# A change to a kernel

A Trainium2 kernel in raw Bass. Each change is traced through the code before it is run; then its result is given, and at the end why.

## The inputs

From the reference program:

~~~python
D_MODEL = 1024
BATCH = 1
SEQ = 512
DEPTH = 2
CHUNK = 64
N_META = 16
D_FF = 2816
N_BRANCH = 3
BRANCH_W = 512
RW_HEADS = 8
RW_HEAD = 64
RW_LORA_W = 64
RW_LORA_A = 64
RW_LORA_G = 128
RW_COLS = 3 * BRANCH_W + RW_LORA_W + RW_LORA_A + RW_LORA_G
RW_GN_EPS = 64e-5
ML_HEADS = 4
ML_HEAD = 128
ML_CONV = 4
ML_CHUNK = 64
ML_COLS = 4 * BRANCH_W + 2 * ML_HEADS
DSA_HEADS = 8
DSA_HEAD = 64
DSA_LATENT = 128
IDX_HEADS = 8
IDX_HEAD = 64
TOPK_MAX = 256
QBLOCK = 128
DSA_COLS = BRANCH_W + DSA_LATENT + IDX_HEADS * IDX_HEAD + IDX_HEAD + IDX_HEADS
GATE_COLS = N_BRANCH * D_MODEL
N_IN = RW_COLS + ML_COLS + DSA_COLS + GATE_COLS
NORM_EPS = 1e-6
kernel_name = "hybrid_rwkv7_mlstm_dsa_macaron_encoder"
_drawn_inputs = setup_inputs
def setup_inputs(seed: int = 0) -> dict:
    key = jax.random.key(seed)
    ks = iter(jax.random.split(key, 32))
    f32 = jnp.float32
    def nrm(shape, scale):
        return jax.random.normal(next(ks), shape, f32) * scale
    return {
        "x": nrm((BATCH, SEQ, D_MODEL), 1.0),
        "meta_tokens": nrm((N_META, D_MODEL), 1.0),
        "norm_gain": 1.0 + nrm((DEPTH, 6, D_MODEL), 0.02),
        "ffn_w_in": nrm((DEPTH, 2, D_MODEL, 2 * D_FF), D_MODEL ** -0.5),
        "ffn_w_out": nrm((DEPTH, 2, D_FF, D_MODEL), D_FF ** -0.5),
        "w_in": nrm((DEPTH, D_MODEL, N_IN), D_MODEL ** -0.5),
        "rw_mu": jax.random.uniform(next(ks), (DEPTH, RW_COLS), f32),
        "rw_w0": jnp.linspace(-6.5, -1.5, BRANCH_W, dtype=f32) + nrm((DEPTH, BRANCH_W), 0.1),
        "rw_w_up": nrm((DEPTH, RW_LORA_W, BRANCH_W), RW_LORA_W ** -0.5),
        "rw_a0": nrm((DEPTH, BRANCH_W), 0.1),
        "rw_a_up": nrm((DEPTH, RW_LORA_A, BRANCH_W), RW_LORA_A ** -0.5),
        "rw_g_up": nrm((DEPTH, RW_LORA_G, BRANCH_W), RW_LORA_G ** -0.5),
        "rw_k_k": 0.85 + nrm((DEPTH, BRANCH_W), 0.02),
        "rw_k_a": 1.0 + nrm((DEPTH, BRANCH_W), 0.02),
        "rw_r_k": nrm((DEPTH, RW_HEADS, RW_HEAD), 0.1),
        "rw_gn_gain": 1.0 + nrm((DEPTH, BRANCH_W), 0.02),
        "rw_gn_bias": nrm((DEPTH, BRANCH_W), 0.02),
        "ml_conv_w": nrm((DEPTH, ML_CONV, 2 * BRANCH_W), ML_CONV ** -0.5),
        "ml_conv_b": nrm((DEPTH, 2 * BRANCH_W), 0.02),
        "ml_i_bias": nrm((DEPTH, ML_HEADS), 0.1),
        "ml_f_bias": jnp.linspace(3.0, 6.0, ML_HEADS, dtype=f32) + nrm((DEPTH, ML_HEADS), 0.1),
        "ml_norm_gain": 1.0 + nrm((DEPTH, BRANCH_W), 0.02),
        "dsa_kv_norm": 1.0 + nrm((DEPTH, DSA_LATENT), 0.02),
        "dsa_w_uk": nrm((DEPTH, DSA_HEADS, DSA_HEAD, DSA_LATENT), DSA_HEAD ** -0.5),
        "dsa_w_uv": nrm((DEPTH, DSA_HEADS, DSA_LATENT, DSA_HEAD), DSA_LATENT ** -0.5),
        "w_branch": nrm((DEPTH, N_BRANCH, BRANCH_W, D_MODEL), BRANCH_W ** -0.5),
        "w_out": nrm((DEPTH, D_MODEL, D_MODEL), D_MODEL ** -0.5),
    }
def setup_inputs(seed=0):
    import zlib
    import numpy as np
    out = dict(_drawn_inputs(seed))
    spreads = {}
    factors = {'rw_k_k': 3.073,
     'rw_gn_gain': 2.938,
     'ml_conv_b': 2.812,
     'ml_i_bias': 64.0,
     'ml_norm_gain': 2.836,
     'dsa_kv_norm': 3.766}
    for name, (base, spread) in spreads.items():
        noise = np.random.default_rng([zlib.crc32(name.encode()), seed]).standard_normal(out[name].shape)
        drawn = base * np.exp(spread * noise) if base else spread * noise
        out[name] = __import__('jax').numpy.asarray(drawn.astype(out[name].dtype))
    for name, factor in factors.items():
        out[name] = (out[name] * factor).astype(out[name].dtype)
    return out
~~~

## The kernel

This version passes the check below. Parts that the changes do not touch are left out, as marked.

~~~python
import math
from contextlib import ExitStack
import numpy as np
import concourse.bass as bass
from concourse import mybir
F32 = mybir.dt.float32
F32R = mybir.dt.float32r
ALU = mybir.AluOpType
ACT = mybir.ActivationFunctionType
AX = mybir.AxisListType.X
ds = bass.ds
P = 128
D_MODEL, SEQ, N_META, DEPTH, D_FF = 1024, 512, 16, 2, 2816
T = SEQ + N_META
H2 = T // 2
KD = D_MODEL // P
# ... lines 17 to 23 left out
N_IN = C_GATE + 3 * D_MODEL
EPS = 1e-6
# ... lines 26 to 33 left out
G_NORM, G_CONVW, G_CONVB, G_MU, G_W0, G_A0, G_KK, G_KA, G_RK, G_GG, G_GB, G_MLN, G_KVN = (
    0, 48, 80, 88, 102, 106, 110, 114, 118, 122, 126, 130, 134)
G_END = 135
T_R, T_K, T_V, T_WA, T_G = 0, 4, 8, 12, 13
T_MQ, T_MK, T_MV, T_MO = 14, 18, 22, 26
# ... lines 39 to 44 stand in the diff
    def __init__(self, t0):
        self.t0 = t0
        self.a, self.n = (2, H2) if t0 == 0 else (1, T - t0)
# ... lines 48 to 52 left out
class Chain:
    def __init__(self, eng, s):
        self.eng, self.s, self.n, self.base = eng, s, 0, 0
    def __call__(self, ins):
        self.n += 1
        ins.then_inc(self.s, 1)
# ... lines 59 to 66 left out
def build_program(nc, x, meta_tokens, norm_gain, ffn_w_in, ffn_w_out, w_in, rw_mu, rw_w0, rw_w_up,
# ... lines 68 to 71 left out
    with ctx:
# ... lines 73 to 77 left out
        def S(name):
            if name not in named:
                if len(named) == len(signals):
                    signals.append(sem(f"signal{len(signals)}"))
                named[name] = signals[len(named)]
            return named[name]
        def sb(stack, name, shape, dt=F32, side="left"):
            names[name] = names.get(name, 0) + 1
            return stack.enter_context(nc.sbuf_tensor(f"{name}_{names[name]}", shape, dt, side=side))
        PS = ctx.enter_context(nc.psum_tensor("PS", [P, 8, 512], F32))
        h = sb(ctx, "h", [P, KD, T])
        fo = sb(ctx, "fo", [P, KD, T])
        uh = sb(ctx, "u_high", [P, KD, T], F32R)
        ul = sb(ctx, "u_low", [P, KD, T], F32R)
        ssq = nc.alloc_sbuf_tensor_at("ssq", [P, 3, T], F32, offset=nc.sbuf_base - 3 * T * 4)
        ident = sb(ctx, "ident", [P, P])
        ones = sb(ctx, "ones", [P, P])
# ... lines 95 to 101 left out
        dve_own, act_own, pool_own, pe_own = sem("dve_own"), sem("act_own"), sem("pool_own"), sem("pe_own")
# ... lines 103 to 109 left out
        def exact(dst, wh, wl, xh, xl, first, final):
            nc.tensor.matmul(dst, wh, xh, start=first, stop=False)
# ... lines 112 to 121 left out
        def token_sums(src, weights, nw):
            for m in range(4):
                for j, (t0, n) in enumerate(ST_):
                    c = 4 * nw * j + nw * m
                    last = nc.tensor.matmul(PS[0:n, 0, c:c + nw], src(m)[:, t0:t0 + n], weights, start=True, stop=True)
            return last
        def token_sums_out(rq, nw, a, b, op0, op1):
            c = 4 * nw * (len(ST_) - 1)
            n = ST_[-1][1]
            nc.vector.tensor_scalar(rq[:, 0:c], PS[:, 0, 0:c], a, b, op0, op1)
            return nc.vector.tensor_scalar(rq[0:n, c:c + 4 * nw], PS[0:n, 0, c:c + 4 * nw], a, b, op0, op1)
        def token_spread(lhs, m):
# ... lines 134 to 139 stand in the diff
            return ap.rearrange("p (a n) -> p a n", a=2)
        class Params:
            def __init__(self, st):
                self.pa = sb(st, "pa", [P, P])
                self.pb = sb(st, "pb", [P, P])
            def load(self, sp, l):
# ... lines 146 to 152 left out
                for src in (rw_mu, rw_w0, rw_a0, rw_k_k, rw_k_a, None, rw_gn_gain, rw_gn_bias,
                            ml_norm_gain, dsa_kv_norm):
                    if src is None:
# ... lines 156 to 159 left out
                    n = src.shape[-1] // P
                    sp.dma_start(pb[at:at + n, :], src[ds(l, 1)].rearrange("a (k p) -> (a k) p", p=P)
# ... lines 162 to 164 left out
            def turn(self, pe, bank):
                pe.wait_ge(S("params_come"), 13 * 16)
                nc.tensor.transpose(bank[:, 0:G_MU], self.pa[0:G_MU, :], ident[0:G_MU, 0:G_MU])
                n = G_END - G_MU
                nc.tensor.transpose(bank[:, G_MU:G_END], self.pb[0:n, :], ident[0:n, 0:n]
                                    ).then_inc(S("params_turned"), 1)
            def out(self, v, bank):
                v.wait_ge(S("params_turned"), 1)
                nc.vector.tensor_copy(prm[:], bank[:, 0:G_END]).then_inc(S("params"), 1)
        def phase_start(st):
            xt = sb(st, "xt", [P, 5, D_MODEL])
            firstp = Params(st)
            with nc.Block() as block:
# ... lines 178 to 184 left out
                def _(g):
                    own = Chain(g, pool_own)
                    own(g.memset(ident[:], 0.0))
# ... lines 188 to 194 stand in the diff
                        own(g.tensor_copy(eye2[b:b + 64, :], ident[b:b + 64, b:b + 64]))
                    own(g.memset(pairmask[:], 1.0))
                    for b in (0, 64):
# ... lines 198 to 205 left out
                    for kind, (value, step, base) in enumerate(
# ... lines 207 to 216 left out
                def _(pe):
                    pe.wait_ge(S("ident"), 1)
                    for j, (t0, n) in enumerate(QT):
                        pe.wait_ge(S(f"tokens_come{j}"), 16)
                        for q in range(2):
                            if j >= 4:
                                pe.wait_ge(S("h_out"), 2 * (j - 4) + q + 1)
                            for f in range(4):
                                c = (4 * q + f) * P
                                last = nc.tensor.transpose(PS[:, 2 * (j % 4) + q, f * P:f * P + n],
                                                           xt[0:n, j, c:c + P], ident[0:n, 0:n])
# ... lines 228 to 233 stand in the diff
                    nc.vector.memset(ssq[:], 0.0).then_inc(dve_own, 1)
                    for j, (t0, n) in enumerate(QT):
                        for q in range(2):
                            v.wait_ge(S("turned"), 2 * j + q + 1)
                            nc.vector.tensor_copy(h[:, 4 * q:4 * q + 4, t0:t0 + n], PS[:, 2 * (j % 4) + q].rearrange(
                                "p (f n) -> p f n", n=P)[:, :, 0:n]).then_inc(S("h_out"), 1)
                    firstp.out(v, PS[:, 2])
        class Lead:
            def __init__(self, st, ring, pre, banks, later):
# ... lines 243 to 249 stand in the diff
                return prm[:, self.pre + k:self.pre + k + 1]
            def root(self, act, x):
                act.wait_ge(S("recip"), x + 1)
                nc.scalar.activation(self.rq[:, x], self.rq[:, x], ACT.Sqrt).then_inc(S("rsqrt"), 1)
            def scalar(self, act, between=None):
                nc.scalar.activation(self.rq[:, 0], ones[:, 0:8], ACT.Sqrt).then_inc(S("table"), 1)
# ... lines 256 to 260 left out
                for k in range(KD):
                    act.wait_ge(S("h_new"), k + 1)
                    if self.later:
                        nc.scalar.activation(uh[:, k], h[:, k], ACT.Copy, scale=self.gain(k)).then_inc(S("u_high"), 1)
                    if k >= 2:
                        act.wait_ge(S("h_summed"), k - 1)
                    nc.scalar.activation(self.ring[k % 2], h[:, k], ACT.Square).then_inc(S("squares"), 1)
# ... lines 268 to 272 left out
                else:
                    self.root(act, 1)
                    for k in range(KD):
                        act.wait_ge(S("normed"), k + 1)
# ... lines 277 to 287 stand in the diff
                    last = nc.tensor.matmul(self.spread[:, t0:t0 + n],
                                            self.rq[0:n, x, j:j + 1].broadcast_to([n, P]), ident[0:n, 0:n],
                                            start=True, stop=True)
                last.then_inc(S("spread"), 1)
            def occupy(self, pe, count):
# ... lines 293 to 307 stand in the diff
                    last = nc.tensor.matmul(self.wide_sums[:, a], ones[:], self.ring[k % 2][:, a * H2:(a + 1) * H2],
                                            start=k == 0, stop=k == KD - 1)
                last.then_inc(S("h_summed"), 1)
            def factor(self, v, own, x):
# ... lines 312 to 319 stand in the diff
                own = Chain(v, S("norm_own"))
                v.wait_ge(S("table"), 1)
                own(nc.vector.memset(self.rq[:], 1.0))
                v.wait_ge(S("summed"), 1)
                self.factor(v, own, 0)
                v.wait_ge(S("spread"), 1)
                def low(k):
                    v.wait_ge(S("u_high"), k + 1)
                    nc.vector.scalar_tensor_tensor(out=ul[:, k], in0=h[:, k], scalar=self.gain(k),
                                                   in1=uh[:, k].bitcast(F32), op0=ALU.mult, op1=ALU.subtract
# ... lines 330 to 338 stand in the diff
                    low(KD - 1)
                v.wait_ge(S("h_summed"), KD)
                if self.later:
                    own(nc.vector.tensor_scalar(halves(rs[:]), self.wide_sums, 1.0 / D_MODEL, EPS, ALU.mult, ALU.add))
# ... lines 343 to 347 left out
                def subtract(k):
                    v.wait_ge(S("u_high"), k + 1)
                    nc.vector.tensor_tensor(ul[:, k], self.ring[k % 4], uh[:, k].bitcast(F32), ALU.subtract
                                            ).then_inc(S("u_low"), 1)
                for k in range(KD):
                    if k >= 4:
                        v.wait_ge(S("u_low"), k - 3)
                    nc.vector.scalar_tensor_tensor(out=self.ring[k % 4], in0=h[:, k], scalar=self.gain(k),
# ... lines 356 to 360 left out
        def phase_post_norm(st):
            lead = Lead(st, None, None, (4, 6, 0), False)
            with nc.Block() as block:
                @block.scalar
                def _(act):
                    lead.scalar(act)
                @block.tensor
                def _(pe):
                    lead.tensor_post(pe)
                @block.vector
                def _(v):
                    lead.vector(v)
        class Out:
# ... lines 374 to 379 left out
            def put(self, act, m, ready):
# ... lines 381 to 385 left out
                if m >= 2:
                    act.wait_ge(S("added"), max(1, m - 2))
                nc.scalar.activation(cut.of(ssq[:, m % 2]), ps, ACT.Square).then_inc(S("out_squares"), 1)
                nc.scalar.activation(cut.of(fo[:, m]), ps, ACT.Copy, scale=self.gs[:, m:m + 1]
                                     ).then_inc(S("out_put"), 1)
            def add(self, v):
                for m in range(1, KD - 1):
                    v.wait_ge(S("out_squares"), m + 1)
                    if m == 1 and self.cut.t0:
                        nc.vector.memset(ssq[:, 1:3, 0:self.cut.t0], 0.0)
                    if m > 1:
                        v.wait_ge(S("added"), m - 1)
                    t = slice(self.cut.t0, T)
                    nc.vector.tensor_tensor(ssq[:, 2, t], ssq[:, 2, t] if m > 1 else ssq[:, 0, t], ssq[:, m % 2, t],
                                            ALU.add).then_inc(S("added"), 1)
        def phase_ffn(hh, hl, l, which, pre, gain, cut):
            with ExitStack() as st:
# ... lines 403 to 412 left out
                first = [(t, k0) for k0 in (0, 4) for t in range(2)] + [(t, k0) for t in (2, 3) for k0 in (0, 4)]
                out = Out(st, gain, 0.5, S("unit_done"), cut)
                lead = Lead(st, [hid[:, 0], hid[:, 1]], pre, (4, 6, 0), True)
                nextp = Params(st) if which and l + 1 < DEPTH else None
                with nc.Block() as block:
                    @block.sync
                    def _(sp):
                        def load(n, r, src):
                            sp.wait_ge(S("split"), n + 1)
                            sp.sem_inc(S("asked"), 1)
                            sp.dma_start(W[:, r, 0:src.shape[1]], src).then_inc(landed[r], 16)
                        sp.sem_inc(S("split"), R)
                        for n, (t, k0) in enumerate(first):
                            load(n, n % R, wi[:, k0:k0 + 4, t // 2 * P + t % 2 * D_FF:t // 2 * P + t % 2 * D_FF + P])
                        if nextp:
                            nextp.load(sp, l + 1)
# ... lines 429 to 449 left out
                    def _(pe):
# ... lines 451 to 464 left out
                        lead.tensor_post(pe)
                        for k in range(KD):
# ... lines 467 to 472 left out
                            lead.tensor_square(pe, k)
# ... lines 474 to 480 left out
                        for u in range(NOUT):
                            m, (k0, nk) = u // len(PARTS), PARTS[u % len(PARTS)]
                            pe.wait_ge(S("split"), NIN + u + 1 + R)
                            if k0 == 0:
                                if m < 4:
                                    pe.wait_ge(dve_evac, 2 * KF + m + 1)
                                else:
                                    pe.wait_ge(S("out_put"), m - 3)
# ... lines 489 to 493 left out
                                    last = exact(PS[:, 2 * (m % 4) + a, 0:cut.n], WH[:, u % R, k - k0], WL[:, u % R, k - k0],
                                                 hh[:, k, half], hl[:, k, half], k == 0, k == KF - 1)
                            last.then_inc(S("unit_done"), 1)
# ... lines 497 to 505 stand in the diff
                            act.wait_ge(landed[r], 16 * turn + 16)
                            act.wait_ge(S("unit_done"), n + 1)
                            act.sem_inc(S("act_passed"), 1)
                            nc.scalar.activation(WH[:, r, 0:nk], W[:, r, 0:nk], ACT.Copy).then_inc(S("high"), 1)
                        def silu(i, j):
# ... lines 511 to 517 stand in the diff
                        silu(0, 0)
                        with act.Fori(1, NI) as i:
                            for s in range(4):
                                for q in range(2):
# ... lines 522 to 535 left out
                    def _(v):
                        lead.vector(v)
# ... lines 538 to 563 left out
                        out.add(v)
                        if nextp:
                            v.wait_ge(S("gs"), 1)
                            nextp.out(v, PS[:, 0])
# ... lines 568 to 571 left out
        def phase_merge(gates, vg, y_of, mh, ml, ring, l, gain, cut, st):
            R = 4
            W, WH, WL = ring
# ... lines 575 to 590 left out
            at_unit = {u: i for i, u in enumerate(units)}
# ... lines 592 to 596 left out
            with nc.Block() as block:
                @block.sync
                def _(sp):
                    for u, (kind, s, m, k0) in enumerate(units):
# ... lines 601 to 604 left out
                        src = (wb[:, 4 * s:4 * s + 4, m * P:(m + 1) * P] if kind == "b" else
                               wo[:, k0:k0 + 4, m * P:(m + 1) * P] if kind == "o" else
                               wv[:, k0:k0 + 4, C_GATE + s * D_MODEL + m * P:C_GATE + s * D_MODEL + (m + 1) * P])
                        sp.dma_start(W[:, u % R], src).then_inc(landed[u % R], 16)
# ... lines 609 to 650 left out
                def _(pe):
                    for u, (kind, s, m, k0) in enumerate(units):
# ... lines 653 to 663 left out
                        else:
                            if k0 == 0:
# ... lines 666 to 669 left out
                                else:
                                    pe.wait_ge(S("out_put"), m - 3)
                            dst, x, high_, low_, nk = PS[:, 2 * (m % 4):2 * (m % 4) + cut.a, 0:cut.n], k0, mh, ml, KD
                        for j in range(4):
# ... lines 674 to 676 left out
                                pe.wait_ge(S("mixture"), k0 + j + 1)
                            for a in range(cut.a):
                                half = cut.span(a)
# ... lines 680 to 687 stand in the diff
                    own = Chain(v, dve_own)
                    tt = nc.vector.tensor_tensor
                    def y_low(s):
# ... lines 691 to 699 left out
                    for s in (1, 2):
                        y_low(s)
                        for m in range(KD):
# ... lines 703 to 713 left out
                            own(tt(x, x, part[:, q % 2, cut.t0:T], ALU.add))
# ... lines 715 to 717 left out
                    out.add(v)
        def phase_end(st):
            ot = sb(st, "ot", [P, 4, D_MODEL])
# ... lines 721 to 745 left out
        def phase_rwkv(pj, pj_dsa, tok, y_of, l, st):
            s1, s2, s3, s4 = (sb(st, f"rw_s{i}", [P, 4, T]) for i in range(4))
            gup = sb(st, "gup", [P, BW])
            rq = sb(st, "rw_rq", [P, 8 * len(ST_)])
            early = st.enter_context(ExitStack())
            lora = sb(early, "lora", [P, BW])
            th = sb(early, "th", [P, T])
            omka = sb(early, "omka", [P, 4])
            wide = sb(early, "wide", [P, 4, len(ST_), P])
            def widen(wide, name):
                for m in range(4):
                    nc.vector.tensor_copy(
                        wide[:, m].rearrange("p j (b n) -> p j b n", b=2),
                        rq[:].rearrange("p (j c) -> p j c", c=8)[:, :, 2 * m:2 * m + 2].unsqueeze(3)
                        .broadcast_to([P, len(ST_), 2, 64])).then_inc(S(name), 1)
# ... lines 761 to 769 left out
            def chunked(t):
                return t.rearrange("p a n -> p (a n)").rearrange("p (c a t) -> p c a t", a=4, t=CH)
            c_c, b_c, p_c, v_c, bt_c, ct_c = (chunked(t) for t in (s4[:], k_, a_, kh, s1[:], s3[:]))
            omm = sb(early, "omm", [P, 14])
            raw = fo[:, 0:4]
            RAW = 4
            lead = Lead(early, [s4[:, 0], s4[:, 1]], G_NORM + 2 * KD, (0, 2, 4), True)
            ORDER = (T_WA,) + tuple(range(T_K, T_K + 4)) + (T_G,) + tuple(range(T_R, T_R + 4)) + tuple(
                range(T_V, T_V + 4))
            nrw = len(ORDER)
            columns = [((0, P * t, P),) for t in ORDER] + [((0, C_DSA + P * t, P),) for t in range(9)] + [
                ((0, C_KIDX, 72), (72, C_IG, 8))]
            dense = Dense(early, w_in[ds(l, 1)].rearrange("a (k p) n -> p (a k) n", p=P), columns, None, (4, 6, 2, 0) + (4, 6) * 10,
# ... lines 783 to 785 left out
            with nc.Block() as block:
                @block.sync
                def _(sp):
                    for u in range(dense.RING):
                        dense.load(sp, u)
                    for dst, src in ((lora[0:64], rw_w_up), (lora[64:P], rw_a_up), (gup[:], rw_g_up)):
                        sp.dma_start(dst, src[ds(l, 1)].rearrange("a k n -> (a k) n")).then_inc(loaded, 16)
# ... lines 793 to 805 left out
                def _(v):
                    own = Chain(v, dve_own)
                    nc.vector.tensor_scalar(omm[:], prm[:, G_MU:G_MU + 14], -1.0, 1.0, ALU.mult, ALU.add
                                            ).then_inc(S("omm"), 1)
                    own(nc.vector.tensor_scalar(omka[:], prm[:, G_KA:G_KA + 4], -1.0, 1.0, ALU.mult, ALU.add))
                    lead.vector(v)
                    own(nc.vector.memset(rq[:], 1.0))
                    v.wait_ge(S("rs"), 1)
                    def scaled(i):
# ... lines 815 to 822 left out
                        bank = dense.bank[i]
                        nc.vector.tensor_tensor(halves(dst), PS[0:n, bank:bank + 2, 0:H2], halves(rs[0:n]), ALU.mult
                                                ).then_inc(S("d_out"), 1)
                    def mix(i):
# ... lines 827 to 829 left out
                        own(nc.vector.scalar_tensor_tensor(
                            out=pj[:, t, 1:T], in0=raw[:, i % RAW, 0:T - 1], scalar=col(G_MU, t), in1=pj[:, t, 1:T],
                            op0=ALU.mult, op1=ALU.add))
# ... lines 833 to 842 left out
                    own(nc.vector.tensor_tensor_scan(fl(s2[:]), fl(s3[:]), fl(s1[:]), 0.0, ALU.mult, ALU.add))
# ... lines 844 to 847 left out
                    own(token_sums_out(rq, 2, 1e-24, 0.0, ALU.max, ALU.add))
                    nc.vector.reciprocal(rq[:], rq[:]).then_inc(S("kappa_recip"), 1)
# ... lines 850 to 858 left out
                    for m in range(4):
                        own(nc.vector.tensor_scalar(s4[:, m], a_[:, m], col(G_KA, m), omka[:, m:m + 1],
                                                    ALU.mult, ALU.add))
                    own(nc.vector.tensor_tensor(k_, k_, s4[:], ALU.mult))
# ... lines 863 to 884 left out
                def _(act):
# ... lines 886 to 891 left out
                    def decay(dst, src, scale):
                        nc.scalar.activation(dst, src, ACT.Exp, scale=scale).then_inc(S("decays"), 1)
# ... lines 894 to 908 left out
                    lead.scalar(act, first_high)
# ... lines 910 to 933 left out
                    nc.scalar.activation(s4[:], kh, ACT.Square).then_inc(S("kappa_squares"), 1)
# ... lines 935 to 945 left out
                    nc.scalar.activation(rq[:], rq[:], ACT.Sqrt).then_inc(S("kappa_rsqrt"), 1)
# ... lines 947 to 954 left out
                def _(pe):
# ... lines 956 to 963 left out
                    def spread_out(m):
# ... lines 965 to 967 left out
                        for j, (t0, n) in enumerate(ST_):
# ... lines 969 to 973 left out
                    lead.tensor_post(pe)
                    dense.leading_pair(pe, S("u_low"), lead.tensor_square)
# ... lines 976 to 989 left out
                    token_sums(lambda m: s4[:, m], per_parity, 2).then_inc(S("kappa_sums"), 1)
# ... lines 991 to 997 left out
                    for j, (t0, n) in enumerate(QT):
# ... lines 999 to 1002 left out
            early.close()
# ... lines 1004 to 1029 left out
            with nc.Block() as block:
                @block.vector
                def _(v):
                    own = Chain(v, dve_own)
                    tt = nc.vector.tensor_tensor
                    def add_inputs(p, c):
# ... lines 1036 to 1038 left out
                        tt(state[:], sps, nn[:, c], ALU.add).then_inc(S("state"), 1)
                    nc.vector.memset(state[:], 0.0).then_inc(S("state"), 1)
                    for g in range(NG):
# ... lines 1042 to 1049 left out
                        own(tt(za[:], sg[:, s, :, 0], eye2[:].unsqueeze(1).broadcast_to([P, GC, 64]), ALU.add))
# ... lines 1051 to 1057 left out
                        own(tt(zb[:], zps, za[:], ALU.add))
# ... lines 1059 to 1062 left out
                        tt(za[:], zps, zb[:], ALU.add).then_inc(S("powers"), 1)
                        v.wait_ge(S("last_factor"), g + 1)
                        tt(zb[:], zps, za[:], ALU.add).then_inc(S("inverse"), 1)
# ... lines 1066 to 1074 left out
                        for c in range(GC):
                            tt(qp[:, c].rearrange("p (a t) -> p a t", a=4), zps[:, c].rearrange("p (a t) -> p a t", a=4),
                               tokens(r_, g, c), ALU.add)
                        v.wait_ge(S("decayed"), GC * (g + 1))
                        own(tt(mm[:].rearrange("p c a n -> p c (a n)"), mm[:].rearrange("p c a n -> p c (a n)"),
                               PS[:, 0:GC, 0:256], ALU.add))
# ... lines 1081 to 1084 left out
                def _(act):
                    copy = lambda dst, src: nc.scalar.activation(dst, src, ACT.Copy)
# ... lines 1087 to 1091 left out
                    for g in range(NG):
# ... lines 1093 to 1107 left out
                        if g < KD:
                            act.wait_ge(S("u_scaled"), g + 1)
                            nc.scalar.activation(normed[:], normed[:], ACT.Copy, scale=lead.gain(g)
# ... lines 1111 to 1134 left out
                def _(pe):
                    def both(dst, lhs, rhs, start=True, stop=True):
                        for sl in PAR:
                            last = nc.tensor.matmul(dst(sl), lhs(sl), rhs(sl), start=start, stop=stop,
                                                    skip_group_check=True)
# ... lines 1140 to 1155 left out
                    for g in range(NG):
# ... lines 1157 to 1170 left out
                        for c in range(GC):
                            whole = lambda t, sl: t[sl, GC * g + c].rearrange("p a t -> p (a t)")
                            for k, src in enumerate((p_c, v_c, bt_c, ct_c)):
                                last = both(lambda sl: tps[sl, c, k], lambda sl: whole(src, sl), lambda sl: eye2[sl])
# ... lines 1175 to 1232 left out
            with nc.Block() as block:
# ... lines 1234 to 1237 left out
                def _(v):
                    own = Chain(v, dve_own)
# ... lines 1240 to 1252 left out
                    def joined(m):
                        v.wait_ge(S("scaled"), m + 1)
                        v.wait_ge(S("bonus_out"), m + 1)
                        stt(out=y[:, m], in0=y[:, m], scalar=col(G_GG, m), in1=s1[:, m], op0=ALU.mult, op1=ALU.add
                            ).then_inc(S("joined"), 1)
                    def gated(m):
                        v.wait_ge(S("joined"), m + 1)
                        v.wait_ge(S("gates"), m + 1)
                        stt(out=halves(y[:, m]), in0=halves(y[:, m]), scalar=col(G_GB, m), in1=pair(G_PAIR[m]),
                            op0=ALU.add, op1=ALU.mult).then_inc(S("gated"), 1)
                    bonus_terms(0)
                    for m in range(4):
                        v.wait_ge(S("sum_y"), m + 1)
                        stt(out=halves(y[:, m]), in0=pair(m), scalar=-1.0 / 64, in1=halves(y[:, m]),
                            op0=ALU.mult, op1=ALU.add).then_inc(S("centred"), 1)
# ... lines 1268 to 1271 left out
                    own(token_sums_out(rq, 2, 1.0 / 64, GN_EPS, ALU.mult, ALU.add))
                    nc.vector.reciprocal(rq[:], rq[:]).then_inc(S("var_recip"), 1)
# ... lines 1274 to 1285 left out
                def _(act):
# ... lines 1287 to 1290 left out
                    nc.scalar.activation(rq[:], rq[:], ACT.Sqrt).then_inc(S("var_rsqrt"), 1)
                @block.tensor
                def _(pe):
                    def sums(src, weights, q, name):
                        for a in range(2):
                            last = nc.tensor.matmul(pair(q)[:, a], weights, src[:, a * H2:(a + 1) * H2],
                                                    start=True, stop=True)
                        last.then_inc(S(name), 1)
                    def squares(m):
                        pe.wait_ge(S("y_squares"), m + 1)
                        for j, (t0, n) in enumerate(ST_):
# ... lines 1302 to 1305 left out
                    def bonus(m):
                        pe.wait_ge(S("bonus_terms"), m + 1)
                        sums(s2[:, m], half_ones[:], B_PAIR[m], "bonus")
                    def spread_out(m):
                        for j, (t0, n) in enumerate(ST_):
                            for b in range(2):
                                c = 8 * j + 2 * m + b
                                last = nc.tensor.matmul(spread(S_PAIR[m])[64 * b:64 * b + 64, t0:t0 + n],
                                                        rq[0:n, c:c + 1].broadcast_to([n, 64]), ident[0:n, 0:n],
                                                        start=True, stop=True)
                        last.then_inc(S("var_spread"), 1)
                    def gates(m):
                        sums(pj[:, T_G], gup[:, m * P:(m + 1) * P], G_PAIR[m], "gates")
                    for m in range(4):
                        sums(y[:, m], half_ones[:], m, "sum_y")
# ... lines 1321 to 1340 left out
        class Dense:
            UK = 4
            def __init__(self, st, wv, columns, put, banks, pair=False, ring=None, ahead=(), cut=WHOLE, size=3):
                self.RING = size
                if ring:
                    self.W, self.WH, self.WL = ring
# ... lines 1347 to 1354 left out
                self.bank = [banks[t % len(banks)] for t in range(self.tiles)]
                self.freed = [max([x + 1 for x in range(t) if self.bank[x] == self.bank[t]], default=0)
# ... lines 1357 to 1398 left out
            def product(self, u, j):
                r, (t, k0) = u % self.RING, self.order[u]
                k = k0 + j
                bank = self.bank[t]
                m = sum(n for _, _, n in self.columns[t])
                for a in range(self.cut.a):
                    half = self.cut.span(a)
                    last = exact(PS[0:m, bank + a, 0:self.cut.n], self.WH[:, r, j, 0:m], self.WL[:, r, j, 0:m],
# ... lines 1407 to 1429 left out
            def after(self, act, given, whole=True, upto=None):
                while whole and KD * (self.emptied + 1) <= given:
                    t = self.emptied
                    act.wait_ge(S("d_unit"), self.per * (t + 1))
                    bank = self.bank[t]
                    self.put(act, t, PS[:, bank:bank + self.cut.a, 0:self.cut.n]).then_inc(S("d_out"), 1)
# ... lines 1436 to 1439 left out
        def phase_dsa(pj, tok, of_ml, y_of, l, st):
# ... lines 1441 to 1457 left out
            NQ = len(QT)
# ... lines 1459 to 1476 left out
            with nc.Block() as block:
# ... lines 1478 to 1487 left out
                def _(pe):
                    def index(j, hd):
                        t0, n = QT[j + 1]
# ... lines 1491 to 1499 left out
                    def logits(j, hd):
                        t0, n = QT[j]
# ... lines 1502 to 1510 left out
                    def turn(j, hd):
                        n = QT[j][1]
# ... lines 1513 to 1516 left out
                        for m in list(range(1, j + 1)) + [0]:
                            if m == 0 and j == NQ - 1:
                                pe.wait_ge(S("y"), e // 2)
                            k0, kn = QT[m]
# ... lines 1521 to 1523 left out
                    def values(j, a):
                        n = QT[j][1]
# ... lines 1526 to 1529 left out
                        for m in range(j + 1):
                            k0, kn = QT[m]
                            for b in range(2):
                                hd = 2 * a + b
                                last = nc.tensor.matmul(PS[64 * b:64 * b + 64, 5, 0:n], vh[0:kn, m, 64 * hd:64 * hd + 64],
                                                        pt[0:kn, b, m, 0:n], start=m == 0, stop=m == j,
                                                        skip_group_check=True)
                        last.then_inc(S("value_made"), 1)
                    pe.wait_ge(S("ckv_squares"), 1)
                    for a in range(2):
                        last = nc.tensor.matmul(PS[:, a, 0:H2], ones[:], sq[:, a * H2:(a + 1) * H2],
# ... lines 1541 to 1555 left out
                    for j, (t0, n) in enumerate(QT):
# ... lines 1557 to 1562 left out
                    for j, (t0, n) in enumerate(QT):
# ... lines 1564 to 1583 left out
                def _(act):
                    def relus(j, hd):
                        s, q = j * H + hd, hd % 2
                        n1, nk1 = QT[j + 1][1], sum(QT[j + 1])
# ... lines 1588 to 1592 left out
                    def exponentials(j, hd):
                        n, nk = QT[j][1], sum(QT[j])
# ... lines 1595 to 1599 left out
                    def probabilities(j, hd):
                        n, nk = QT[j][1], sum(QT[j])
# ... lines 1602 to 1606 left out
                    def turned_out(j, hd):
                        n = QT[j][1]
# ... lines 1609 to 1618 left out
                    def values_out(j, a):
                        t0, n = QT[j]
# ... lines 1621 to 1633 left out
                    for j, (t0, n) in enumerate(QT):
# ... lines 1635 to 1663 left out
                def _(v):
                    own = Chain(v, dve_own)
                    assert TOPK == 16 * H
                    def scores(j):
                        n, nk = QT[j][1], sum(QT[j])
                        for hd in range(H):
# ... lines 1670 to 1674 left out
                            else:
                                own(nc.vector.scalar_tensor_tensor(
                                    out=score[0:n, 0:nk], in0=relu[0:n, q, 0:nk], scalar=wi[0:n, j, hd:hd + 1],
                                    in1=score[0:n, 0:nk], op0=ALU.mult, op1=ALU.add))
# ... lines 1679 to 1740 left out
        def phase_mlstm(pj, vg, tok, gates, y_of, ring, l, cut, st):
            H = 4
            MQ, MK, MO = 0, 4, 8
            NS = len(ST_)
# ... lines 1745 to 1759 left out
            rq = sb(st, "ml_rq", [P, 4 * len(ST_)])
# ... lines 1761 to 1774 left out
            OUT_FIRST, OUT_REST = PS[:, 3, 0:P], (PS[:, 4], PS[:, 5])
            SCORE_BANK = (0, 2, 0, 1, 2)
            sums = lambda hd: OUT_REST[hd % 2][:, 0:4 * NS]
# ... lines 1778 to 1789 left out
            with nc.Block() as block:
                @block.sync
                def _(sp):
                    for c, src in enumerate((ml_i_bias, ml_f_bias)):
                        sp.dma_start(ibf[:, c:c + 1], src[ds(l, 1)].rearrange("a h -> h a")).then_inc(loaded, 16)
# ... lines 1795 to 1797 left out
                def _(pe):
# ... lines 1799 to 1809 left out
                    def values(e):
# ... lines 1811 to 1821 left out
                        last.then_inc(S("summed"), 1)
                    def column_sums(dst, src, hd, name):
                        for j, (t0, n) in enumerate(ST_):
                            last = nc.tensor.matmul(dst[0:n, 4 * j + hd:4 * j + hd + 1], src[:, t0:t0 + n],
                                                    ones[:, 0:1], start=True, stop=True, skip_group_check=True)
                        last.then_inc(S(name), 1)
# ... lines 1828 to 1833 left out
                    def occupy(count):
                        for _ in range(count):
                            nc.tensor.matmul(PS[:, 6, 0:P], ones[:], ones[:], start=True, stop=True,
                                             skip_group_check=True)
# ... lines 1838 to 1919 left out
                def _(v):
# ... lines 1921 to 2019 left out
                    for e, (hd, i) in enumerate(steps):
# ... lines 2021 to 2025 left out
                        if e >= 2:
                            v.wait_ge(S("summed"), e - 1)
# ... lines 2028 to 2051 left out
                def _(act):
# ... lines 2053 to 2084 left out
                    def first_out(hd):
                        act.wait_ge(S("summed"), NS * hd + 1)
                        nc.scalar.activation(hy[:, hd, 0:P], OUT_FIRST, ACT.Copy).then_inc(S("first_out"), 1)
                    def sums_out(hd):
                        act.wait_ge(S("summed"), NS * (hd + 1))
# ... lines 2090 to 2124 left out
        for l in range(DEPTH):
# ... lines 2126 to 2132 left out
            with ExitStack() as outer:
# ... lines 2134 to 2137 left out
                with ExitStack() as late:
# ... lines 2139 to 2153 left out
                    ring = tuple(sb(outer, n, [P, 4, 4, P], dt)
# ... lines 2155 to 2185 left out
~~~

## The check

Each version is built for the chip and then run in the instruction-level simulator with its race detector on. The run must end, and the outputs must be finite and agree with the reference within bounds. A version can fail by a data race, a semaphore race, a deadlock, NaN or inf, wrong values, a read of memory that it has not written, or a refusal by the build. The simulator fills memory that was never written with NaN and refuses most reads of bytes that still belong to an earlier tile.

## Change 1, to the kernel above

~~~diff
--- before.py
+++ after.py
@@ -39,6 +39,7 @@
 T_DQ, T_CKV, T_QI = 30, 34, 35
 NPROJ = 39
 EARLY = 4
+POST_BANK = 4
 QT = [(0, N_META)] + [(N_META + P * j, P) for j in range(SEQ // P)]
 ST_ = [(s, min(P, T - s)) for s in range(0, T, P)]
 class Cut:
@@ -134,6 +135,15 @@
             for j, (t0, n) in enumerate(ST_):
                 last = nc.tensor.matmul(spread(m)[:, t0:t0 + n], lhs(j)[0:n], ident[0:n, 0:n], start=True, stop=True)
             return last
+        def token_square_sums(bank, src, first, last):
+            for j, (t0, n) in enumerate(ST_):
+                ins = nc.tensor.matmul(PS[0:n, bank, 64 * j:64 * j + 64], src[:, t0:t0 + n], ones[:, 0:64],
+                                       start=first and j == 0, stop=last, skip_group_check=True)
+            return ins
+        def early_sums(pe):
+            pe.wait_ge(S("out_put"), KD - 1)
+            pe.wait_ge(S("added"), KD - 2)
+            token_square_sums(POST_BANK, ssq[:, 2], True, False)
         def spread(m):
             return PS[:, 2 * m:2 * m + 2].rearrange("p a n -> p (a n)")[:, 0:T]
         def halves(ap):
@@ -188,7 +198,7 @@
                     own(g.affine_select(out=ident[:], in_=ident[:], compare_op=ALU.not_equal, fill=1.0,
                                         base=0, pattern=[[-1, P]], channel_multiplier=1))
                     g.sem_inc(S("ident"), 1)
-                    g.memset(ones[:], 1.0)
+                    g.memset(ones[:], 1.0).then_inc(S("ones_set"), 1)
                     own(g.memset(half_ones[:], 0.0))
                     for b in (0, 64):
                         own(g.memset(half_ones[b:b + 64, b:b + 64], 1.0))
@@ -228,6 +238,10 @@
                             last.then_inc(S("turned"), 1)
                     pe.wait_ge(S("h_out"), 4)
                     firstp.turn(pe, PS[:, 2])
+                    pe.wait_ge(dve_own, 2)
+                    pe.wait_ge(S("ones_set"), 1)
+                    pe.wait_ge(S("h_out"), 2 * len(QT))
+                    token_square_sums(POST_BANK, ssq[:, 2], True, False)
                 @block.vector
                 def _(v):
                     nc.vector.memset(fo[:], 0.0).then_inc(dve_own, 1)
@@ -243,7 +257,7 @@
                 self.ring, self.pre, self.later = ring, pre, later
                 self.rq = sb(st, "rq", [P, 2, 8])
                 self.idle = PS[:, banks[2], 0:P]
-                self.sums = PS[:, banks[0]]
+                self.bank = banks[0]
                 self.wide_sums = PS[:, banks[0]:banks[0] + 2, 0:H2]
                 self.spread = PS[:, banks[1]:banks[1] + 2].rearrange("p a n -> p (a n)")[:, 0:T]
             def gain(self, k):
@@ -277,11 +291,6 @@
                         nc.scalar.activation(uh[:, k], self.ring[k % 4], ACT.Copy).then_inc(S("u_high"), 1)
                         if between:
                             between(act, k)
-            def column_sums(self, src, first, last):
-                for j, (t0, n) in enumerate(ST_):
-                    ins = nc.tensor.matmul(self.sums[0:n, 64 * j:64 * j + 64], src[:, t0:t0 + n], ones[:, 0:64],
-                                           start=first and j == 0, stop=last, skip_group_check=True)
-                return ins
             def spread_out(self, pe, x):
                 pe.wait_ge(S("rsqrt"), x + 1)
                 for j, (t0, n) in enumerate(ST_):
@@ -293,15 +302,14 @@
                 for _ in range(count):
                     nc.tensor.matmul(self.idle, ones[:], ones[:], start=True, stop=True)
             def tensor_post(self, pe):
-                self.column_sums(ssq[:, 2], True, False)
-                self.column_sums(ssq[:, 1], False, True).then_inc(S("summed"), 1)
+                token_square_sums(POST_BANK, ssq[:, 1], False, True).then_inc(S("summed"), 1)
                 self.occupy(pe, 4)
                 self.spread_out(pe, 0)
                 self.occupy(pe, 12 if self.later else 8 if self.pre is not None else 0)
             def tensor_square(self, pe, k):
                 pe.wait_ge(S("squares"), k + 1)
                 if not self.later:
-                    self.column_sums(self.ring[k % 2], k == 0, k == KD - 1).then_inc(S("h_summed"), 1)
+                    token_square_sums(self.bank, self.ring[k % 2], k == 0, k == KD - 1).then_inc(S("h_summed"), 1)
                     self.occupy(pe, 1 if k < KD - 1 else 4)
                     return
                 for a in range(2):
@@ -312,8 +320,9 @@
                 full = len(ST_) - 1
                 m = ST_[full][1]
                 rq = self.rq[:, x]
-                nc.vector.tensor_scalar(rq[:, 0:full], self.sums[:, 0:64 * full:64], 1.0 / D_MODEL, EPS, ALU.mult, ALU.add)
-                own(nc.vector.tensor_scalar(rq[0:m, full:full + 1], self.sums[0:m, 64 * full:64 * full + 1], 1.0 / D_MODEL,
+                sums = PS[:, self.bank if x else POST_BANK]
+                nc.vector.tensor_scalar(rq[:, 0:full], sums[:, 0:64 * full:64], 1.0 / D_MODEL, EPS, ALU.mult, ALU.add)
+                own(nc.vector.tensor_scalar(rq[0:m, full:full + 1], sums[0:m, 64 * full:64 * full + 1], 1.0 / D_MODEL,
                                             EPS, ALU.mult, ALU.add))
                 nc.vector.reciprocal(rq, rq).then_inc(S("recip"), 1)
             def vector(self, v):
@@ -330,9 +339,9 @@
                                                    ).then_inc(S("u_low"), 1)
                 for k in range(KD):
                     own(nc.vector.tensor_tensor(fo[:, k], fo[:, k], self.spread, ALU.mult))
-                    nc.vector.tensor_tensor(h[:, k], h[:, k], fo[:, k], ALU.add).then_inc(S("h_new"), 1)
                     if self.later and k:
                         low(k - 1)
+                    nc.vector.tensor_tensor(h[:, k], h[:, k], fo[:, k], ALU.add).then_inc(S("h_new"), 1)
                 if self.pre is None:
                     return
                 if self.later:
@@ -497,9 +506,9 @@
                         if nextp:
                             pe.wait_ge(S("out_put"), KD - 3)
                             nextp.turn(pe, PS[:, 0])
-                        else:
-                            pe.wait_ge(S("out_put"), KD - 3)
-                            lead.occupy(pe, 7)
+                        early_sums(pe)
+                        if not nextp:
+                            lead.occupy(pe, 5)
                     @block.scalar
                     def _(act):
                         def high(n, turn, r, nk):
@@ -511,7 +520,7 @@
                             act.wait_ge(S("gate_out"), 2 * i + j + 1)
                             nc.scalar.activation(sg[:, j, cut.t0:T], sg[:, j, cut.t0:T], ACT.Silu).then_inc(act_evac, 1)
                         def first_high(act, k):
-                            for n in {None: (0, 1), 0: (2,), 1: (3,), 5: (4,), 6: (5,), 7: (6,)}.get(k, ()):
+                            for n in {None: (0, 1, 2, 3), 5: (4,), 6: (5,), 7: (6,)}.get(k, ()):
                                 high(n, n // R, n % R, 4)
                         lead.scalar(act, first_high)
                         high(7, 1, 3, 4)
@@ -680,8 +689,8 @@
                                 last = exact(dst[:, a], WH[:, u % R, j], WL[:, u % R, j], high_[:, x + j, half],
                                              low_[:, x + j, half], x + j == 0, x + j == nk - 1)
                         last.then_inc(done, 1)
-                    pe.wait_ge(S("out_put"), KD - 3)
-                    for _ in range(7):
+                    early_sums(pe)
+                    for _ in range(5):
                         nc.tensor.matmul(PS[:, 0, 0:P], ones[:], ones[:], start=True, stop=True)
                 @block.vector
                 def _(v):
~~~

### Trace

1. The hunks in order.
 - `POST_BANK = 4` is a new module constant.
 - `token_square_sums(bank, src, first, last)` and `early_sums(pe)` are new. They read `ssq[:, 2]` and `ones`, write `PS[.., bank, 64*j : 64*j+64]`, and `early_sums` waits on `out_put` and `added`.
 - The `ones` memset now increments `ones_set`.
 - `phase_start` on PE waits on `dve_own`, `ones_set` and `h_out`, then sums `ssq[:, 2]` into bank 4.
 - `Lead` keeps `self.bank = banks[0]` in place of `self.sums`; its `column_sums` is removed.
 - `tensor_post` does only the `ssq[:, 1]` half, into bank 4.
 - `factor` reads bank 4 for x = 0 and `self.bank` for x = 1.
 - `vector` puts `low(k - 1)` ahead of the `h_new` add.
 - The FFN tail calls `early_sums`, with 5 idle matmuls instead of 7.
 - `first_high` moves weight units 2 and 3 to the front.
 - The merge tail calls `early_sums`, with 5 idle matmuls.

2. Start phase: are the operands of the first sums written? `nc.vector.memset(fo[:], 0.0).then_inc(dve_own, 1)` and the `ssq` memset bring `dve_own` to 2, and PE waits for 2. `ones` comes from Pool with its own increment, and PE waits for 1. `ident` was already awaited. Bank 4 holds the transposes of j = 2 (2*(2%4)+0 = 4), and `h_out` reaches 2*5 = 10 only after every copy out of those banks. So the write to bank 4 follows the last DVE read of it. `firstp` uses bank 2, a different bank.

3. Accumulation across phases: with `first=True`, j = 0 has start=True on 128 partitions, which clears the bits of bank 4 in all four quadrants. j = 1..4 then overwrite their own columns 64..319. The last has n = 528-512 = 16 rows. The later call with `first=False` adds. The Trainium skill's PSUM page says bits and data persist until TensorE changes them, so the split group survives a block boundary if no matmul with start touches bank 4 between the halves.

4. FFN tail: who still uses bank 4? Output tile m writes banks 2*(m%4)+a, so m = 2 and m = 6 use banks 4 and 5, and m = 7 uses 6 and 7. `pe.wait_ge(S("out_put"), KD - 1)` is 7, reached when ScalarE's copy of m = 6 completes. The Square of m = 6 precedes that copy on the same strict FIFO queue. `added` >= 6 is the add for m = 6, so `ssq[:, 2]` holds tiles 0..6, and tile 7 lands in `ssq[:, 1]` (7%2 = 1). The add loop `range(1, KD - 1)` ends at 6, so nothing writes `ssq[:, 2]` later. The idle matmuls and `nextp.turn` there go to bank 0. No clash.

5. Merge tail: the same waits, and its idle matmuls write `PS[:, 0, 0:P]`. Its output tiles use the same 2*(m%4) banks. For a cut with t0 nonzero, `ssq[:, 1:3, 0:t0]` is memset at m = 1, five adds before the awaited count on the same queue, each separated by `v.wait_ge(S("added"), m - 1)`. Nothing on the printed lines points to a fault there.

6. FFN lead, banks (4, 6, 0): the sums are in bank 4, the spread in 6 and 7, idle in bank 0. `wide_sums` covers banks 4 and 5 and is written by `tensor_square` after `squares`, which follow `h_new`, which follow the spread and hence `factor(…, 0)`'s reads. Bank 4 is therefore read before it is reused. Idle matmuls stay out of it.

7. `low(k - 1)` before the add of k: it waits for `u_high` >= k. ScalarE issues `u_high` k after `h_new` >= k, and at trip k the count is k already (trip 1: one add done; trip 7: seven). `low(KD - 1)` follows the loop. No cycle.

8. `first_high`: units 0..3 now all come in its `None` call. Their loads come first in `first`, four ring slots (`high(7, 1, 3, 4)` is turn 1, slot 3, so R = 4). `sp.sem_inc(S("split"), R)` lets all four loads go without a split. ScalarE also waits for `unit_done` >= n + 1; the increment that seeds it is not printed. Units 0 and 1 already wait on it in the `None` call, and the rest of the seeding cannot be judged here.

9. RWKV lead: which banks? `lead = Lead(early, [s4[:, 0], s4[:, 1]], G_NORM + 2 * KD, (0, 2, 4), True)` is outside the diff, so `banks[2]` is 4 and `self.idle = PS[:, banks[2], 0:P]` is bank 4, columns 0..127. Previously the sums of this lead lay in `banks[0]` = 0, so idle work in bank 4 was harmless. Now the sums lie in bank 4 as well.

10. Following that phase on PE: `lead.tensor_post(pe)` runs `token_square_sums(POST_BANK, ssq[:, 1], False, True).then_inc(S("summed"), 1)`, then at once `self.occupy(pe, 4)`: four matmuls `nc.tensor.matmul(self.idle, ones[:], ones[:], start=True, stop=True)` into bank 4. On DVE, `v.wait_ge(S("summed"), 1)` is followed by `factor(v, own, 0)`, with `sums = PS[:, self.bank if x else POST_BANK]`, reading columns 0, 64, 128 and 192, then 256 for 16 rows.

11. Does a line order the idle matmuls after the read? Between `summed` and `occupy` PE has no wait; the first one is `pe.wait_ge(S("rsqrt"), x + 1)` in `spread_out`, after all four. So PE writes columns 0..127 of bank 4 while DVE may be reading columns 0 and 64. Both addresses and bank × quadrant coincide, and the skill's PSUM page calls such an access pair from two engines a collision. If the writes came first, the sums for tokens 0..255 would read as 128, a finite wrong value; but the pair is unordered on every schedule.

12. Reached when? `phase_start`, the first FFN and its tail come before this phase and show nothing failing. The RWKV lead then runs in layer 0. No waits disappear there that could cause a hang.

13. Forecast: the certain fault is the TensorE write of `self.idle` against the VectorE read of `sums` in bank 4 in the RWKV phase, with nothing between `summed` and `rsqrt`. Wrong values would be its consequence, so the race detector should report it first. The start phase, tails, `low` reorder and weight prefetch closed as far as their lines are printed. The version should fail by a data race.

Verdict before the run: it fails with a data race (chance of passing: 4 in 100).

### Result

The version failed with a data race.

~~~text
PsumBankConflict: PSUM bank conflict (core 0): DVE READ(PS) and the earlier PE WRITE(PS) both use PSUM bank 4, partitions 0-31, and nothing orders them: the earlier instruction is PE instruction #3276 and engine DVE is only synchronized with PE instructions through #3272.
Prior Instruction I-3621 :  PE Matmult out=[dt.float32@PS_set+2048:[[4096, 128], [1, 128]]] in=[dt.float32@ones_1_set:[[128, 128], [1, 128]], dt.float32@ones_1_set:[[128, 128], [1, 128]]] start_tensor_calc=True stop_tensor_calc=True tile_size=(128, 128) tile_position=(0, 0) 
Current Instruction I-3134 : DVE TensorScalarPtr wait:S[signal7]>=1 out=[dt.float32@rq_2_set:[[16, 128], [1, 4]]] in=[dt.float32@PS_set+2048:[[4096, 128], [64, 4]], 0.0009765625, 0.000001] op0=AluOpType.mult reverse0=False op1=AluOpType.add reverse1=False apply_transpose=False is_tensor_scalar_addr=False is_scalar_tensor_tensor=False is_tensor_tensor_scan=False negate_second_output=False 
~~~

## Trying a fix

Steps 9 to 11 found it. `PS_set+2048` is bank 4 (4 * 512); DVE instruction I-3134 is the first read in `factor`, PE instruction I-3621 an idle `ones` matmul. PE #3276 is four past #3272, matching `self.occupy(pe, 4)`. The idle target must leave bank 4.

~~~diff
--- before.py
+++ after.py
@@ -783,5 +783,5 @@
             raw = fo[:, 0:4]
             RAW = 4
-            lead = Lead(early, [s4[:, 0], s4[:, 1]], G_NORM + 2 * KD, (0, 2, 4), True)
+            lead = Lead(early, [s4[:, 0], s4[:, 1]], G_NORM + 2 * KD, (0, 2, 6), True)
             ORDER = (T_WA,) + tuple(range(T_K, T_K + 4)) + (T_G,) + tuple(range(T_R, T_R + 4)) + tuple(
                 range(T_V, T_V + 4))
~~~

Idle matmuls go to bank 6, apart from the sums in bank 4, the wide sums in 0 and 1 and the spread in 2 and 3. The dense tile in bank 6 comes later on the same PE queue and likely starts its own group. No count or space changes. The remaining risk is a later fault in the merge tail or the last cut, or a left-out user of bank 4 or 6 before `tensor_post`. Chance of passing: 87 in 100.

The patched version passed the check.

The start flag of the dense tile in bank 6 and the PE work before `tensor_post` stand in left-out lines, so for them only the run speaks. It confirms that the idle matmuls in bank 6 leave no conflict that the check reports; the patched version was not run on a chip. The patch cures the fault and gives up neither an overlap nor a part of the change. "The idle target must leave bank 4" is too strong: a PE wait for `recip` before `occupy` would also order the pair. The printed leads with `(4, 6, 0)` idle in bank 0 and need no mending.

## Why change 1 failed

The deciding rule is in the Trainium skill's PSUM page: two engines may not touch one bank × quadrant at once. On a chip that raises `PSUM_COLLISION`, and colliding reads mostly return wrong data; idle matmuls landing first would leave 128 in columns 0 and 64 (not run). Before change 1 the separate banks of sums and idle work protected these lines, with no wait needed.

The trace in hindsight. The verdict before the run was right. Steps 9 to 11 decided it, and they hold. Step 3 is too narrow: a matmul without start, or a VectorE or ScalarE write, into those columns of bank 4 between the halves would spoil the sum too. Step 8 left the seeding of `unit_done` open because its lines are left out, and step 12 took the phase order from unprinted lines. The pass of the patched version settles in the simulator the open points of steps 3 and 8, the split sum in bank 4 and the earlier weight units, and it bears out step 7 on the `low` reorder.

To carry over. When a change moves a PSUM result to a fixed bank shared by several callers, check for each caller's unchanged bank list what else uses that bank, idle matmuls included, from the result's first matmul until the reader's answer.
